# A change to a kernel

A Trainium2 kernel in raw Bass. Each change is traced through the code before it is run; then its result is given, and at the end why.

## The inputs

From the reference program:

~~~python
D_MODEL = 2048
BATCH = 1
SEQ = 128
DEPTH = 1
DEC_BATCH = 1
DEC_SEQ = 512
PAST_LEN = 128
GRID_W = 64
N_MOD = 6
EPS = 1e-6
DN_HEADS = 8
DN_DK = 128
DN_DV = 128
DN_CHUNK = 64
CONV_K = 3
QK_W = DN_HEADS * DN_DK
V_W = DN_HEADS * DN_DV
GM_GROUPS = 8
GM_CH = 128
GM_WIDTH = GM_GROUPS * GM_CH
GM_CHUNK = 128
N_IN = 2 * QK_W + 2 * V_W + 4 * DN_HEADS + 2 * GM_WIDTH + 2 * D_MODEL
PEER_HEADS = 8
PEER_NKEYS = 128
PEER_EXPERTS = PEER_NKEYS * PEER_NKEYS
PEER_DKEY = 256
PEER_TOPK = 16
PEER_TOKEN_BLOCK = 128
kernel_name = "hybrid_deltanet_gmlp_peer_diffusion_step"
_drawn_inputs = setup_inputs
def setup_inputs(seed: int = 0) -> dict:
    key = jax.random.key(seed)
    ks = jax.random.split(key, 32)
    f32 = jnp.float32
    L, D = DEPTH, D_MODEL
    nrm = lambda k, shape, scale: jax.random.normal(k, shape, f32) * scale
    dt = jnp.exp(jax.random.uniform(ks[11], (L, 2, DN_HEADS), f32, np.log(1e-3), np.log(1e-1)))
    return {
        'x_prompt': nrm(ks[0], (BATCH, SEQ, D), 1.0),
        'x_sample': nrm(ks[1], (DEC_BATCH, DEC_SEQ, D), 1.0),
        'state_delta': nrm(ks[2], (DEC_BATCH, DEPTH, 2, DN_HEADS, DN_DK, DN_DV), DN_DK ** -0.5),
        'c': nrm(ks[3], (DEC_BATCH, D), 1.0),
        'c_ctx': nrm(ks[4], (D,), 1.0),
        'w_mod': nrm(ks[5], (L, D, N_MOD * D), D ** -0.5),
        'b_mod': nrm(ks[6], (L, N_MOD * D), 0.02),
        'norm_mix': 1.0 + nrm(ks[7], (L, D), 0.02),
        'w_in': nrm(ks[8], (L, D, N_IN), D ** -0.5),
        'conv_w': nrm(ks[9], (L, CONV_K, 2 * QK_W + V_W), CONV_K ** -0.5),
        'dn_a_log': jnp.log(jax.random.uniform(ks[10], (L, 2, DN_HEADS), f32, 1.0, 16.0)),
        'dn_dt_bias': dt + jnp.log(-jnp.expm1(-dt)),
        'dn_norm': 1.0 + nrm(ks[12], (L, DN_DV), 0.02),
        'gm_norm': 1.0 + nrm(ks[13], (L, GM_WIDTH), 0.02),
        'gm_w_s': nrm(ks[14], (L, GM_GROUPS, GM_CHUNK, GM_CHUNK), GM_CHUNK ** -0.5),
        'gm_b_s': 1.0 + nrm(ks[15], (L, GM_GROUPS, GM_CHUNK), 0.02),
        'w_branch_a': nrm(ks[16], (L, V_W, D), V_W ** -0.5),
        'w_branch_b': nrm(ks[17], (L, GM_WIDTH, D), GM_WIDTH ** -0.5),
        'w_out': nrm(ks[18], (L, D, D), D ** -0.5),
        'norm_ffn': 1.0 + nrm(ks[19], (L, D), 0.02),
        'peer_w_query': nrm(ks[20], (L, D, PEER_HEADS, PEER_DKEY), D ** -0.5),
        'peer_sub_keys': nrm(ks[21], (L, PEER_HEADS, 2, PEER_NKEYS, PEER_DKEY // 2), (PEER_DKEY // 2) ** -0.5),
        'peer_u': nrm(ks[22], (L, PEER_EXPERTS, D), D ** -0.5),
        'peer_v': nrm(ks[23], (L, PEER_EXPERTS, D), PEER_HEADS ** -0.5),
        'norm_final': 1.0 + nrm(ks[24], (D,), 0.02),
    }
def setup_inputs(seed=0):
    import zlib
    import numpy as np
    out = dict(_drawn_inputs(seed))
    spreads = {}
    factors = {'dn_norm': 22.505,
     'gm_norm': 20.016,
     'gm_b_s': 22.832,
     'norm_ffn': 10.89,
     'norm_final': 8.146}
    for name, (base, spread) in spreads.items():
        noise = np.random.default_rng([zlib.crc32(name.encode()), seed]).standard_normal(out[name].shape)
        drawn = base * np.exp(spread * noise) if base else spread * noise
        out[name] = __import__('jax').numpy.asarray(drawn.astype(out[name].dtype))
    for name, factor in factors.items():
        out[name] = (out[name] * factor).astype(out[name].dtype)
    return out
~~~

## The kernel

This version passes the check below. Parts that the changes do not touch are left out, as marked.

~~~python
import math
from contextlib import ExitStack
import numpy as np
import concourse.bass as bass
from concourse import mybir
from concourse.alu_op_type import AluOpType as ALU
ACT = mybir.ActivationFunctionType
AX_X = mybir.AxisListType.X
F32 = mybir.dt.float32
I32 = mybir.dt.int32
U32 = mybir.dt.uint32
P = 128
D = 2048
KD = D // P
# ... lines 15 to 17 left out
H = 8
HD = H * P
# ... lines 20 to 25 left out
LEVELS = 7
# ... lines 27 to 36 left out
DENSE = 224
# ... lines 38 to 40 left out
TOKENS = 8
# ... lines 42 to 48 left out
        self.engine, self.sem, self.count = engine, sem, 0
# ... lines 50 to 57 left out
def after(e, sem, n):
    if n > 0:
        e.wait_ge(sem, n)
def wide(ap, n):
    return ap.unsqueeze(2).to_broadcast([P, ap.shape[1], n])
def over(ap, n):
    return ap.unsqueeze(1).to_broadcast([P, n, ap.shape[1]])
RING, E, HL, C, DD, BG, ARENA = 0, 8192, 12288, 20480, 32768, 41216, 50176
def allocate(nc, ctx):
# ... lines 67 to 84 left out
    t.log_decay = sb("log_decay", [NB, 2 * H])
    t.beg = sb("beg", [NB, 2 * H])
    t.g = sb("g", [NB, 2 * H])
    t.stat = sb("stat", [64])
    t.ps = ctx.enter_context(nc.psum_tensor("ps", [P, 8, COL], F32))
# ... lines 90 to 103 left out
    t.tile_done = t.sem("tile_done")
    t.tiles = 0
# ... lines 106 to 117 left out
    t.rows, t.issued, t.held = 0, 0, 0
# ... lines 119 to 122 left out
    for g, first, nb in ((c, 0, 1), (l, 1, 4), (p, 1, 1), (r, 2, 3)):
        g.cond, g.first, g.nb, g.nt, g.ctx = min(first, 1), first, nb, nb * P, first == 0
# ... lines 125 to 148 left out
    c.more, l.more = C + 3072, BG
# ... lines 150 to 187 left out
def tile_done(e, t, n):
    e.wait_ge(t.tile_done, t.tiles + n + 1)
# ... lines 190 to 257 left out
def mod_store(pool, t, n):
    pool.wait_ge(t.mod_row, n + 1)
    pool.dma_start(t.mod_rows[:, n * COL:(n + 1) * COL], t.mod_line).then_inc(t.mod_out[n % 2], 16)
def mod_feed(pool, t, a, m, store=True):
    if m + 3 < 4 * M_REST:
        mod_load(pool, t, a, m + 3)
    n = m // 4
    if m % 4 == 2:
        after(pool, t.mod_row, n - 1)
        pool.dma_start(t.mod_bias[n % 2], a["b_mod"][:, (n + M_FIRST) * COL:(n + M_FIRST + 1) * COL]
                       .partition_broadcast(2)).then_inc(t.mod_bias_in[n % 2], 16)
    if m % 4 == 3 and n and store:
        mod_store(pool, t, n - 1)
def take(t, counts, slots, base=0, extra=()):
    t.ids = [*range(base, base + slots), *extra]
    out, t.slots, t.held = [], len(t.ids), t.rows
    for n in counts:
        n = min(n, ROWS - t.rows)
        out.append(range(t.rows, t.rows + n))
        t.rows += n
    for e in range(max(t.held, t.issued), t.rows):
        place_row(t, e, t.ids[(e - t.held) % t.slots])
    return out
# ... lines 281 to 330 left out
def use_rows(dve, nc, t, rows):
    for e in rows:
        slot, full, landed = t.place[e]
        dve.wait_ge(full, landed)
        if turns(t, e):
            weigh(dve, nc, t, e)
        use_row(dve, nc, t, e, slot)
# ... lines 338 to 343 left out
def modulation(nc, t, a, block):
    groups = M_FIRST
    tiles = 4 * groups
# ... lines 347 to 372 left out
    def _(act):
# ... lines 374 to 411 left out
        nc.scalar.activation(t.gate_const[:, 0:16], t.gate_const[:, 0:16], ACT.Exp).then_inc(t.init, 1)
    @block.tensor
    def _(pe):
# ... lines 415 to 430 left out
        for n in range(groups):
            after(pe, copied, n - 1)
            for kq in range(4):
                tile_full(pe, t, 4 * n + kq)
                mm = modulate(pe, t.ps[:, n % 2, :], t, 4 * kq, tile_slot(t, 4 * n + kq), kq == 0, kq == 3)
                mm.then_inc(t.tile_done, 1)
# ... lines 437 to 442 left out
    def _(dve):
# ... lines 444 to 472 left out
        for i, out in ((0, t.shift1), (1, t.scale1)):
            nc.vector.tensor_tensor(out[:], t.ps[:, 2, 2 * KD * i:2 * KD * (i + 1)].rearrange("p (k c) -> p k c", c=2),
                                    wide(bias[:, KD * i:KD * (i + 1)], 2), ALU.add).then_inc(biased, 1)
# ... lines 476 to 479 left out
def mixer_input(nc, t, a, block):
# ... lines 481 to 484 left out
    first = (0, 4, 6, 2)
# ... lines 486 to 500 left out
    def _(pe):
        pe.wait_ge(t.normed_done, NB)
        for k in range(KD):
# ... lines 504 to 507 left out
            for b in range(NB):
                out = t.ps[:, first[k % 4], (b - 1) * P:b * P] if b else t.ps[:, first[k % 4] + 1, 0:P]
                mm = pe.transpose(out, x[b][:, k * P:(k + 1) * P], t.ident[:])
            mm.then_inc(turned, 1)
# ... lines 512 to 524 stand in the diff
    q, ks = g.heads[:, 0:8, 0:P], g.heads[:, 8:16, 0:P]
    gate = lambda ap, h, w=1: ap[:, g.first, h:h + w]
    d.first = 20
    def bank(i):
        return t.ps[:, i, :].rearrange("p (h n) -> p h n", h=4)
    def banks(i):
        return t.ps[:, i:i + 2, :].rearrange("p u (h n) -> p (u h) n", h=4)
    def half(ap, u):
        return ap[:, 4 * u:4 * u + 4]
    def on_tensor(pe, n):
        if n == 19:
            pe.wait_ge(t.heads_done, 2 * H)
            pe.wait_ge(t.norm_step, 4 * H)
            pe.wait_ge(t.gates, 10)
# ... lines 539 to 549 left out
        if n == 22:
# ... lines 551 to 553 left out
            mm.then_inc(s["mt_ps"], 1)
    def on_vector(dve, n):
        if n == 20:
            dve.wait_ge(t.masks_in, 16)
            dve.wait_ge(s["er_done"], 1)
# ... lines 559 to 565 left out
            nc.vector.tensor_tensor(tail, banks(4)[:, :, P - 1], gate(t.log_decay, 0, 8),
                                    ALU.subtract).then_inc(s["diff_done"], 1)
        if n == 21:
            dve.wait_ge(s["gram_ps"], 2)
            for u in range(2):
                dve.wait_ge(s["exp_done"], 2 * u + 1)
                for h in range(4 * u, 4 * u + 4):
                    ins = nc.vector.scalar_tensor_tensor(
                        out=m_[:, h], in0=bank(6 + h // 4)[:, h % 4], scalar=gate(t.beta, h), in1=m_[:, h],
                        op0=ALU.mult, op1=ALU.mult)
            ins.then_inc(made, 1)
            dve.wait_ge(made, 1)
            nc.vector.tensor_tensor(m_, m_, over(t.ident[:], H), ALU.add).then_inc(s["m_done"], 1)
# ... lines 579 to 584 stand in the diff
            dve.wait_ge(s["mt_copied"], 2)
            nc.vector.tensor_tensor(xt, mt, over(nmask[:, 1, 0], H), ALU.mult).then_inc(s["x_done"], 1)
    def on_scalar(act, n, used):
        if n == 19:
            act.wait_ge(t.rows_used, used)
            act.wait_ge(s["decay_ps"], 1)
            nc.scalar.activation(qd, banks(4), ACT.Exp).then_inc(s["er_done"], 1)
        if n == 20:
            for u in range(2):
                for i, (ap, scale) in enumerate(((m_, -1.0), (qk, 1.0))):
                    act.wait_ge(s["diff_done"], 2 * u + i + 1)
                    nc.scalar.activation(half(ap, u), half(ap, u), ACT.Exp, scale=scale).then_inc(s["exp_done"], 1)
            act.wait_ge(s["diff_done"], 5)
            nc.scalar.activation(tail, tail, ACT.Exp).then_inc(s["exp_done"], 1)
        if n == 22:
            act.wait_ge(s["mt_ps"], 1)
            for u in range(2):
                nc.scalar.activation(half(mt, u), bank(6 + u), ACT.Copy).then_inc(s["mt_copied"], 1)
    d.on_tensor, d.on_vector, d.on_scalar = on_tensor, on_vector, on_scalar
    return d
def qkv(nc, t, a, g, block):
    nt, nb, ctx = g.nt, g.nb, g.ctx
# ... lines 607 to 612 left out
    blocks = slice(g.first, g.first + nb)
    beta, log_decay, beg, gl = (x[:, blocks, :] for x in (t.beta, t.log_decay, t.beg, t.g))
    consts_in, conv_step, psum_read, silu_done, sq_done, norm_ps, norm_step, qk_done, gates_ps, gates = (
        t.sem("qk_" + n) for n in ("consts_in", "conv_step", "psum_read", "silu_done", "sq_done", "norm_ps", "norm_step",
                                   "qk_done", "gates_ps", "gates"))
    masks_in = t.sem("qk_masks_in")
    t.heads_done, t.values_done, t.columns_read, t.gates, t.masks_in = qk_done, silu_done, psum_read, gates, masks_in
    tiles, normed = 3 * H, 2 * H
    head = None if ctx else first_batch(nc, t, g)
    t.head, t.norm_step = head, norm_step
# ... lines 623 to 629 stand in the diff
    @block.sync
    def _(sp):
# ... lines 632 to 634 left out
        for n in range(4, tiles):
            load_tile(sp, t, a["w_qkv"], n, n)
            if n == 16:
                sp.dma_start(g.d(4096, 2304), a["c_masks"]).then_inc(masks_in, 16)
    @block.gpsimd
# ... lines 640 to 646 stand in the diff
                    nc.gpsimd.tensor_tensor(heads[:, n - 1, :], s[(n - 1) % 2], norm, ALU.mult).then_inc(qk_done, 1)
                if n == 0:
                    pool.wait_ge(t.index_done, 2)
                gather_until(pool, nc, t, a, min(behind[n].stop + (6 if n < head.first - 1 else 2), t.rows))
    @block.tensor
    def _(pe):
# ... lines 653 to 669 left out
        def gate_rows():
            pe.wait_ge(gates, 1)
# ... lines 672 to 675 left out
        def cumsums():
            pe.wait_ge(gates, 7)
# ... lines 678 to 683 left out
        for n in range(tiles):
# ... lines 685 to 689 left out
            project(pe, t.ps[:, n % 4, 0:nt], tile_slot(t, n), h).then_inc(t.tile_done, 1)
# ... lines 691 to 707 left out
    def _(dve):
# ... lines 709 to 726 left out
        def last_product():
            dve.wait_ge(gates, 9)
            nc.vector.tensor_tensor(beg, beg, beta, ALU.mult).then_inc(gates, 1)
        for n in range(tiles):
# ... lines 731 to 741 left out
            if n == q + 2:
                dve.wait_ge(gates_ps, 2)
                nc.vector.tensor_tensor(beg, raw[:, :, 16:32], over(t.gate_const[:, 16:32], nb),
                                        ALU.add).then_inc(gates, 1)
            if n == q + 3:
                dve.wait_ge(gates, 5)
                nc.vector.scalar_tensor_tensor(out=log_decay, in0=beg, scalar=0.0, in1=log_decay, op0=ALU.max,
                                               op1=ALU.add).then_inc(gates, 1)
                dve.wait_ge(gates, 6)
                nc.vector.scalar_tensor_tensor(out=gl, in0=log_decay, scalar=-1.0,
                                               in1=over(t.gate_const[:, 0:16], nb),
                                               op0=ALU.mult, op1=ALU.mult).then_inc(gates, 1)
            if n == q + 7 and not ctx:
                last_product()
            if n == q + 5:
                dve.wait_ge(gates_ps, 3)
                nc.vector.tensor_copy(log_decay, t.ps[:, sums, 0:16 * nb].rearrange("p (b n) -> p b n", b=nb)
# ... lines 759 to 766 stand in the diff
            act.wait_ge(norm_ps, n + 1)
# ... lines 768 to 770 left out
            else:
                nc.scalar.activation(norm, t.ps[:, 4 + n % 2, 0:nt], ACT.Ln, bias=t.eps).then_inc(norm_step, 1)
                act.wait_ge(norm_step, 2 * n + 1)
                nc.scalar.activation(norm, norm, ACT.Exp, scale=-0.5,
                                     bias=t.q_log if n < H else 0.0).then_inc(norm_step, 1)
        for n in range(tiles):
            if ctx and n % 4 == 0 and n:
# ... lines 778 to 783 stand in the diff
                nc.scalar.activation(s[n % 2], y[n % 2], ACT.Silu).then_inc(silu_done, 1)
                act.wait_ge(silu_done, n + 1)
                after(act, norm_ps, n)
                nc.scalar.activation(sq, s[n % 2], ACT.Square).then_inc(sq_done, 1)
# ... lines 788 to 794 stand in the diff
                nc.scalar.activation(beg, log_decay, ACT.Exp).then_inc(gates, 1)
            if n == q + 1:
                act.wait_ge(gates_ps, 1)
                nc.scalar.activation(gate_part, t.ps[:, sums, 0:nt], ACT.Copy).then_inc(gates, 1)
            if n == q + 2:
                act.wait_ge(gates, 2)
                nc.scalar.activation(beta, raw[:, :, 0:16], ACT.Sigmoid)
                nc.scalar.activation(log_decay, beg, ACT.Abs).then_inc(gates, 1)
                act.wait_ge(gates, 3)
                nc.scalar.activation(log_decay, log_decay, ACT.Exp, scale=-1.0).then_inc(gates, 1)
                act.wait_ge(gates, 4)
# ... lines 806 to 814 stand in the diff
    r8 = t.m[:, RING:RING + 8192].rearrange("p (u h n) -> p u h n", u=8, h=H)
    pms, m_, mt, lev, rhs = [r8[:, 0], r8[:, 6]], *(r8[:, i] for i in (1, 2, slice(3, 5), 5))
    e8 = t.m[:, E:E + 4096].rearrange("p (u h n) -> p u h n", u=4, h=H)
    more = t.m[:, g.more:g.more + 5 * HD].rearrange("p (u h n) -> p u h n", u=5, h=H)
    kd, vn = e8[:, 0], e8[:, 1]
    head = None if ctx else t.head
    qd, qk = [e8[:, 2], e8[:, 3]], [more[:, 0], r8[:, 7]]
    x_, xt = [more[:, 1], more[:, 2]], [more[:, 3], more[:, 4]]
    nmask = g.d(4096, 1792).rearrange("p (r l n) -> p r l n", r=2, l=LEVELS)
# ... lines 824 to 826 left out
    tail = t.stat[:, 0:8]
    h_part = t.m[:, HL + D:HL + 4 * D]
    h_out, h_in = t.sem("dn_h_out"), t.sem("dn_h_in")
    loads = 0 if ctx else 2 * nb - 1
    behind = take(t, [4] * loads, 3, 6)
    def bank(i):
        return t.ps[:, i, :].rearrange("p (h n) -> p h n", h=4)
    def banks(i):
        return t.ps[:, i:i + 2, :].rearrange("p u (h n) -> p (u h) n", h=4)
    def half(ap, u):
        return ap[:, 4 * u:4 * u + 4]
# ... lines 838 to 844 left out
        return 12 * n + (0, 2, 4, 8, 10, 11, 12)[k]
# ... lines 846 to 857 stand in the diff
    def _(sp):
        if not ctx:
            sp.dma_start(t.h_rows, h_part).then_inc(h_out, 16)
        if ctx:
            sp.wait_ge(s["batch_done"], 1)
            sp.dma_start(a["new_state"][0].rearrange("h d e -> d h e"), st).then_inc(s["state_out"], 16)
# ... lines 864 to 870 stand in the diff
        if not ctx:
            sp.wait_ge(t.rows_used, behind[-1].stop)
            sp.dma_start(h_part, t.h_rows).then_inc(h_in, 16)
# ... lines 874 to 876 left out
        sp.wait_ge(s["vn_ps"], 4 * nb)
# ... lines 878 to 884 stand in the diff
            sp.wait_ge(s["state_out"], 32)
    @block.gpsimd
    def _(pool):
        def masked(n, r, k):
# ... lines 889 to 908 stand in the diff
            pool.wait_ge(s["seen_scaled"], n + 1)
# ... lines 910 to 933 stand in the diff
    def _(pe):
        def products(out, lhs, rhs):
            for h in range(H):
                mm = pe.matmul(bank(out + h // 4)[:, h % 4], lhs[:, h], rhs(h), start=True, stop=True)
            return mm
        def turned(out, ap):
            for h in range(H):
                mm = pe.transpose(bank(out + h // 4)[:, h % 4], ap[:, h], t.ident[:])
            return mm
        def half_products(out, u, lhs, rhs):
            for h in range(4 * u, 4 * u + 4):
                mm = pe.matmul(bank(out + u)[:, h % 4], lhs[:, h], rhs[:, h], start=True, stop=True)
            return mm
# ... lines 947 to 963 left out
        def decays(n, r, j, b):
            after(pe, s["vtok_read"] if ctx else s["seen_scaled"], n)
            for h in range(H):
                cum = t.log_decay[:, g.first + b, 8 * r + h:8 * r + h + 1]
                mm = pe.transpose(bank(h // 4)[:, h % 4], cum.to_broadcast([P, P]), t.ident[:])
            mm.then_inc(s["decay_ps"], 1)
        def corner_products(u, lhs, rhs, r):
            rows, cols = slice(64 * (1 - r), 64 * (1 - r) + 64), slice(64 * r, 64 * r + 64)
            for h in range(4 * u, 4 * u + 4):
                mm = pe.matmul(bank(4 + u)[rows, h % 4, cols], lhs[:, h, rows], rhs[:, h, cols], start=True, stop=True,
# ... lines 974 to 981 left out
        def seen_by_keys(n, r, j, b):
            ks = tokens(heads[:, 8:16], b)
            pe.wait_ge(s["state_in"], 16 * (r + 1))
            pe.wait_ge(s["vtok_read"], n + 1)
# ... lines 986 to 992 stand in the diff
            q, ks = tokens(heads[:, 0:8], b), tokens(heads[:, 8:16], b)
            pe.wait_ge(s["diff_done"], 5 * n + 5)
            products(0, ks, lambda h: q[:, h]).then_inc(s["kq_ps"], 1)
        def turn_m(n, r, j, b):
            pe.wait_ge(s["m_done"], n + 1)
# ... lines 998 to 1008 stand in the diff
                mm = half_products(4, u, lhs, x_[n % 2])
            else:
                mm = paired_products(4, u, lhs, x_[n % 2])
            mm.then_inc(s["p_ps"], 1)
        def outputs_out(n, u):
            if 0 < n <= nb:
                pe.wait_ge(s["o_copied"], 2 * (n - 1) + u + 1)
            elif n:
                pe.wait_ge(s["o_read"], 2 * (n - 1 - nb) + u + 1)
# ... lines 1018 to 1038 left out
        def levels(n, r, j, b):
# ... lines 1040 to 1045 left out
            for k in range(1, LEVELS):
                if k < LEVELS - 1:
                    left_products(n, r, k)
                right_products(n, r, k)
                if k < LEVELS - 1:
# ... lines 1051 to 1058 stand in the diff
                if n + 1 < 2 * nb:
                    if k == 3:
                        decays(n + 1, *order[n + 1])
                    if k in (4, 5):
                        gram(n + 1, *order[n + 1], halves=(k - 4,))
        def finish(n, r, j, b):
            if n + 1 < 2 * nb:
                scores_of(n + 1, *order[n + 1])
# ... lines 1067 to 1071 left out
            for u in range(2):
                half_products(2, u, xt[n % 2], vn if ctx else rhs).then_inc(s["vn_ps"], 1)
            if n + 1 < 2 * nb:
                turn_m(n + 1, *order[n + 1])
            if not ctx:
                pe.wait_ge(s["qd_done"], n + 1)
            for u in range(2):
                pe.wait_ge(s["vn_copied"], 2 * n + u + 1)
                for h in range(4 * u, 4 * u + 4):
                    if not ctx:
                        pe.matmul(bank(2 + u)[:, h % 4], qd[n % 2][:, h], st[:, h], start=True, stop=False)
# ... lines 1083 to 1097 stand in the diff
        for n, at in enumerate(order):
            levels(n, *at)
            finish(n, *at)
    @block.vector
    def _(dve):
        step = Chain(dve, s["x_step"])
        def gate(ap, r, b, u, w):
            return ap[:, g.first + b, 8 * r + u:8 * r + u + w]
        def differences(n, u, r, j, b):
            dve.wait_ge(s["decay_ps"] if ctx else s["er_done"], n + 1)
# ... lines 1108 to 1117 left out
        def strict(n, u, r, j, b):
            dve.wait_ge(s["gram_ps"], 2 * n + u + 1)
            dve.wait_ge(s["exp_done"], 5 * n + 2 * u + 1)
            for h in range(4 * u, 4 * u + 4):
                ins = nc.vector.scalar_tensor_tensor(
                    out=m_[:, h], in0=bank(6 + h // 4)[:, h % 4], scalar=gate(t.beta, r, b, h, 1),
                    in1=m_[:, h], op0=ALU.mult, op1=ALU.mult)
            step.sig(ins)
            if u:
                step.sync()
                nc.vector.tensor_tensor(m_, m_, over(t.ident[:], H), ALU.add).then_inc(s["m_done"], 1)
# ... lines 1129 to 1134 stand in the diff
        def second_factor(n, r, j, b):
            dve.wait_ge(s["mt_copied"], 2 * n + 2)
            nc.vector.tensor_tensor(xt[n % 2], mt, over(nmask[:, 1 - r, 0], H), ALU.mult).then_inc(s["x_done"], 1)
        def level(n, r, k):
# ... lines 1139 to 1144 left out
            after(dve, s["xt_done"], 6 * n + k - 1)
            side = slice(0, P) if k < LEVELS - 1 else slice(64 * r, 64 * r + 64)
# ... lines 1147 to 1153 stand in the diff
            for u in range(2):
                strict(0, u, *order[0])
            first_factor(0, *order[0])
            second_factor(0, *order[0])
        for n, at in enumerate(order):
            r, j, b = at
            rows = behind[n] if n < loads else range(0)
            for k in range(1, LEVELS):
                level(n, r, k)
                if k == 1:
# ... lines 1164 to 1172 stand in the diff
                    use_rows(dve, nc, t, rows[0:1])
                elif n + 1 < 2 * nb:
                    if k < 6:
                        differences(n + 1, k - 4, *order[n + 1])
                    if k > 4:
                        strict(n + 1, k - 5, *order[n + 1])
            if n + 1 < 2 * nb:
                first_factor(n + 1, *order[n + 1])
                use_rows(dve, nc, t, rows[1:2])
                second_factor(n + 1, *order[n + 1])
            if r:
                dve.wait_ge(s["o_copied"], 2 * nb)
                for u in range(2):
# ... lines 1186 to 1198 stand in the diff
        def root(n):
            act.wait_ge(s["decay_ps"], n + 1)
            nc.scalar.activation(qd[n % 2], banks(0), ACT.Exp).then_inc(s["er_done"], 1)
        def exponents(n, u):
            for i, (ap, scale) in enumerate(((m_, -1.0), (qk[n % 2], 1.0))):
                act.wait_ge(s["diff_done"], 5 * n + 2 * u + i + 1)
                nc.scalar.activation(half(ap, u), half(ap, u), ACT.Exp, scale=scale).then_inc(s["exp_done"], 1)
            if u:
                act.wait_ge(s["diff_done"], 5 * n + 5)
# ... lines 1208 to 1214 stand in the diff
        def copy_products(n, r, k):
            if k < 3:
                for u in range(2):
                    act.wait_ge(s["p_ps"], 12 * n + 2 * (k - 1) + u + 1)
                    nc.scalar.activation(half(pms[k % 2], u), bank(4 + u), ACT.Copy).then_inc(s["p_copied"], 1)
            elif k < LEVELS - 1:
                act.wait_ge(s["p_ps"], 12 * n + 2 * k)
                for q in range(2 ** (5 - k)):
                    c = mask_column(k, q, r)
                    nc.scalar.activation(groups(pms[k % 2], k, q, r), groups(banks(4), k, q, r), ACT.Copy,
# ... lines 1225 to 1245 left out
        for n, (r, j, b) in enumerate(order):
# ... lines 1247 to 1257 left out
            for u in range(2):
                act.wait_ge(s["vn_ps"], 2 * n + u + 1)
                nc.scalar.activation(half(vn, u), bank(2 + u), ACT.Copy).then_inc(s["vn_copied"], 1)
            if n + 1 < 2 * nb:
                transposed(n + 1)
            if r == 0:
                for u in range(2):
                    act.wait_ge(s["o_ps"], 2 * n + u + 1)
                    nc.scalar.activation(half(o_all[:, b], u), bank(2 + u), ACT.Copy).then_inc(s["o_copied"], 1)
def branches(nc, t, a, g, block):
    nt, nb, ctx, h, o = g.nt, g.nb, g.ctx, g.h, g.o_all
# ... lines 1269 to 1279 left out
    (gm_in, o_step, o_root, oT_ps, oT_read, z_read, o_staged, vg_bank, vg_done, vg_step, mix_ps, mix_read, u_read) = (
        t.sem("br_" + n) for n in ("gm_in", "o_step", "o_root", "oT_ps", "oT_read", "z_read", "o_staged", "vg_bank",
# ... lines 1282 to 1288 stand in the diff
        for n in range(4, H):
# ... lines 1290 to 1299 left out
        for n in range(4):
            load_tile(sp, t, a["w_ga_r"], 2 * H + 8 + n, n)
    @block.gpsimd
    def _(pool):
        pool.wait_ge(t.batch_done, 2 * nb)
        nc.gpsimd.memset(bs_rows, 0.0).then_inc(bs_zero, 1)
        if not ctx:
            gather_rows(pool, nc, t, a, [range(t.held, t.held)], 0)
        pool.wait_ge(o_step, 2 * nb + 2)
        for n in range(H):
# ... lines 1310 to 1312 left out
            if ctx:
                if n in (5, 7):
                    mod_feed(pool, t, a, m0 + n // 2 - 2)
# ... lines 1316 to 1324 left out
    def _(pe):
# ... lines 1326 to 1339 left out
        for n in range(H):
            after(pe, z_read, n - 3)
            if n == 0 and not ctx:
                pe.wait_ge(t.h_in, 16)
            tile_full(pe, t, n)
            project(pe, t.ps[:, n % 4, 0:nt], tile_slot(t, n), h).then_inc(t.tile_done, 1)
            turn(n)
        for c in range(2):
            for kq in range(4):
# ... lines 1349 to 1361 left out
                mm.then_inc(t.tile_done, 1)
        for n in range(H):
# ... lines 1364 to 1367 left out
            project(pe, t.ps[:, n % 4, 0:nt], tile_slot(t, H + 8 + n), h).then_inc(t.tile_done, 1)
# ... lines 1369 to 1371 left out
                mod_sum(pe, t, m0 // 4 + n // 2)
        mix(H - 1)
    @block.vector
    def _(dve):
        dve.wait_ge(t.batch_done, 2 * nb)
        for b in range(nb):
            if b:
                dve.wait_ge(o_step, 2 * b)
            flat = o[:, b].rearrange("p h n -> p (h n)")
# ... lines 1381 to 1453 left out
def merge(nc, t, a, g, block):
    nt, nb, ctx, h, merged = g.nt, g.nb, g.ctx, g.h, g.merged
# ... lines 1456 to 1459 left out
    behind = take(t, [0] * KD if ctx else [2] * 5 + [1] * 9 + [0, 0] if nb == 1 else [10] * (KD - 3) + [8, 0, 0], 5)
# ... lines 1461 to 1486 left out
    def _(pe):
        if joined:
            pe.wait_ge(t.u_read, H)
        for n in range(KD):
            for s, (x, chunks) in enumerate(((h, KD), (on, H), (h, KD), (gm, H))):
# ... lines 1492 to 1497 left out
                project(pe, t.ps[:, 4 * (n % sets) + s, 0:nt], tile_slot(t, 4 * n + s), x,
                        chunks).then_inc(t.tile_done, 1)
# ... lines 1500 to 1507 left out
    def _(act):
# ... lines 1509 to 1512 left out
        if nb == 1:
            act.dma_start(g.x[:, 0], a["x"][0] if ctx else t.x_rows[g.first]).then_inc(ahead, 16)
# ... lines 1515 to 1549 left out
def merge_one(nc, t, a, g, block):
    ctx, h, merged = g.ctx, g.h, g.merged
    sig = [t.m[:, E + i * COL:E + (i + 1) * COL] for i in range(2)]
    row_part, other = t.m[:, E + 2 * COL:E + 3 * COL], t.m[:, E + 3 * COL:E + 4 * COL]
    behind = take(t, [0] * 16 if ctx else [2] * 5 + [1] * 9 + [0, 0], 5)
# ... lines 1555 to 1582 left out
    def _(pe):
# ... lines 1584 to 1591 left out
        for c in range(4):
            for s, (x, tiles) in enumerate(((h, 4), (g.on, 2), (h, 4), (g.gm, 2))):
# ... lines 1594 to 1596 left out
                for kq in range(tiles):
# ... lines 1598 to 1602 left out
                    mm.then_inc(t.tile_done, 1)
# ... lines 1604 to 1610 left out
    def _(act):
# ... lines 1612 to 1617 left out
        act.dma_start(g.x[:, 0], a["x"][0] if ctx else t.x_rows[g.first]).then_inc(ahead, 16)
# ... lines 1619 to 1659 left out
def output_projection(nc, t, a, g, block):
    nb, ctx, merged, x = g.nb, g.ctx, g.merged, g.x
# ... lines 1662 to 1667 left out
    behind = take(t, [12, 4, 4, 4, 4, 4, 3, 2, 0, 0, 0, 0, 0] if last else [0] * (4 * nb + 1), 4)
# ... lines 1669 to 1718 left out
    def _(act):
# ... lines 1720 to 1727 left out
        if last:
            for b in range(nb):
                act.dma_start(x[:, b], t.x_rows[g.first + b]).then_inc(x2_in, 16)
# ... lines 1731 to 1755 left out
    def _(pe):
        if last:
            pe.wait_ge(t.part_step, KD)
        def part_products(c, kq, b):
# ... lines 1760 to 1766 left out
            if b == nb - 1:
                mm.then_inc(t.tile_done, 1)
# ... lines 1769 to 1845 left out
def expert_input(nc, t, a, g, block):
    nb, x, h2t, rows_in, h2_done = g.nb, g.x, g.h2t, t.rows_in, t.h2_done
# ... lines 1848 to 1850 left out
    def _(act):
        t.root(act, nb - 1)
        for b in range(nb):
            act.dma_start(t.x_rows[g.first + b], x[:, b]).then_inc(t.x_spilled, 16)
# ... lines 1855 to 1875 left out
def scores(nc, t, a, g, block):
    nb, nt, ctx, h2t = g.nb, g.nt, g.ctx, g.h2t
# ... lines 1878 to 1908 left out
    tiles = 2 * H
    q_banks, s_first, s_banks = (2, 2, 4) if nb == 3 else (4, 4, 2 if ctx else 4)
    m0 = 6 * H
    behind = take(t, [12, 3, 3, 2, 3, 3, 3, 2, 0] if nb == 3 else [0 if ctx else 4] + [0] * H, 4 if nb == 3 else 3)
# ... lines 1913 to 1962 left out
    def _(pe):
# ... lines 1964 to 1974 left out
        for n in range(tiles):
            after(pe, query_done, n - q_banks + 1)
            tile_full(pe, t, n)
            project(pe, t.ps[:, n % q_banks, 0:nt], tile_slot(t, n), h2t).then_inc(t.tile_done, 1)
# ... lines 1979 to 1991 left out
    def soften(act):
        act.wait_ge(exp_done, 1)
        nc.scalar.activation(g.best, g.best, ACT.Exp).then_inc(exp_done, 1)
# ... lines 1995 to 2015 left out
    def _(dve):
# ... lines 2017 to 2038 left out
        def route(h):
# ... lines 2040 to 2070 left out
            first, second = spot_f[:, 0:n5], spot_f[:, n5:2 * n5]
# ... lines 2072 to 2109 left out
        dve.wait_ge(t.x_spilled, 16 * (NB - 1 + g.first + nb))
# ... lines 2111 to 2126 left out
        nc.vector.tensor_tensor(flat, flat, wide(total, TOPK), ALU.subtract).then_inc(exp_done, 1)
# ... lines 2128 to 2136 left out
def experts(nc, t, a, block):
# ... lines 2138 to 2157 left out
    kept = t.m[:, C + 8192:C + 8192 + KD * DENSE].rearrange("p (c n) -> p c n", n=DENSE)
# ... lines 2159 to 2169 left out
    slot_of, fill, before, last_in, fills = [], [], [], [None] * 4, [0] * 4
# ... lines 2171 to 2197 left out
    behind = take(t, counts, 4)
# ... lines 2199 to 2204 left out
    def _(sp):
        for n in range(4 * HALF):
            if n < 3:
                sp.wait_ge(t.tile_done, base - 3 + n)
# ... lines 2209 to 2224 left out
        for k, rows in enumerate(behind):
# ... lines 2226 to 2233 left out
    def _(pe):
# ... lines 2235 to 2244 left out
        def gates(h, g):
# ... lines 2246 to 2331 left out
    def _(act):
        def gelu(h, s):
            n = settled(h, s)
            bank = t.ps[:, u_banks[h][s % 2], 0:DENSE]
# ... lines 2336 to 2357 left out
        def keep(i):
            for c in range(8 * i, 8 * i + 8):
# ... lines 2360 to 2363 left out
                nc.scalar.activation(kept[:, c], t.ps[:, bank_of[0][c], 0:DENSE], ACT.Copy).then_inc(kept_done, 1)
        def fold(i):
            first, w = passes[1][i]
            act.wait_ge(keys_kept, 3)
            for c in range(first, first + w):
                if c < first + w - 1:
                    act.wait_ge(bank_done, 14 + c + 1 - i)
                else:
                    act.wait_ge(tile, 3 * HALF + 4 * (first + w))
# ... lines 2373 to 2404 left out
        def store(i):
# ... lines 2406 to 2472 left out
    def _(dve):
        def hot(h, g):
# ... lines 2475 to 2479 left out
            elif n == 0:
                dve.wait_ge(keys_kept, 3)
                dve.wait_ge(aux_in, 32)
                dve.wait_ge(t.tile_done, base)
# ... lines 2484 to 2490 left out
        def gate(h, s):
            g = group_at[h].get(s - 1)
            if g is not None:
                bank = t.ps[:, 2 + g % 2, :].rearrange("p (u i) -> p i u", u=TOKENS)
# ... lines 2495 to 2498 left out
                nc.vector.tensor_copy(cols[:, s:HALF], bank[:, s:HALF]).then_inc(gated, 1)
# ... lines 2500 to 2642 left out
        for first, n in PASSES[h]:
# ... lines 2644 to 2651 left out
def constants():
# ... lines 2653 to 2656 left out
    for level in range(LEVELS):
        b = 2 ** level
        half = (i // b) % 2
# ... lines 2660 to 2680 left out
    rows, cols = enc(tokens // 64).astype(np.float32), enc(tokens % 64).astype(np.float32)
# ... lines 2682 to 2731 left out
~~~

## The check

Each version is built for the chip and then run in the instruction-level simulator with its race detector on. The run must end, and the outputs must be finite and agree with the reference within bounds. A version can fail by a data race, a semaphore race, a deadlock, NaN or inf, wrong values, a read of memory that it has not written, or a refusal by the build. The simulator fills memory that was never written with NaN and refuses most reads of bytes that still belong to an earlier tile.

## Change 1, to the kernel above

~~~diff
--- before.py
+++ after.py
@@ -512,13 +512,13 @@
 def first_batch(nc, t, g):
     d = Store()
     names = ("decay_ps", "gram_ps", "kq_ps", "mt_ps", "er_done", "diff_done", "exp_done", "m_done", "tok_done", "x_done",
-             "mt_copied")
+             "mt_copied", "first_masked")
     d.s = s = {n: t.sem("dn_" + n) for n in names}
     made = t.sem("dn_strict_made")
     e8 = t.m[:, E:E + 4096].rearrange("p (u h n) -> p u h n", u=4, h=H)
     more = t.m[:, g.more:g.more + 5 * HD].rearrange("p (u h n) -> p u h n", u=5, h=H)
     m_, mt, qk, qd, x_, xt = e8[:, 1], more[:, 2], more[:, 0], e8[:, 2], more[:, 1], more[:, 3]
-    d.mt = mt
+    d.mt, d.first_level = mt, more[:, 4]
     nmask = g.d(4096, 1792).rearrange("p (r l n) -> p r l n", r=2, l=LEVELS)
     above, below = g.d(5888, P), g.d(6144, P)
     tail = t.stat[:, 0:8]
@@ -579,6 +579,8 @@
             dve.wait_ge(s["m_done"], 1)
             nc.vector.tensor_tensor(x_, m_, over(nmask[:, 0, 0], H), ALU.mult)
         if n == 22:
+            dve.wait_ge(s["mt_ps"], 1)
+            nc.vector.tensor_tensor(d.first_level, banks(6), over(nmask[:, 1, 1], H), ALU.mult).then_inc(s["first_masked"], 1)
             dve.wait_ge(s["exp_done"], 5)
             dve.wait_ge(s["kq_ps"], 1)
             nc.vector.tensor_tensor(qk, banks(4), qk, ALU.mult).then_inc(s["tok_done"], 1)
@@ -623,7 +625,7 @@
     if ctx:
         behind = take(t, [0] * tiles, 6)
     else:
-        behind = take(t, [2] + [5, 4] * 3 + [5, 5, 4] * 4 + [5], 6) + take(t, [3, 3, 2, 0], 0, extra=(2, 3))
+        behind = take(t, [2] + [5, 4] * 3 + [5, 5, 4] * 4 + [5], 6) + take(t, [3, 2, 1, 0], 0, extra=(2, 3))
         head_rows = behind[head.first - 1].stop
     q, sums, raws = (18, 5, 4) if ctx else (4, 6, 7)
     raw = t.ps[:, raws, 0:32 * nb].rearrange("p (b n) -> p b n", b=nb)
@@ -640,7 +642,9 @@
     def _(pool):
         for n in range(tiles):
             if ctx:
-                mod_feed(pool, t, a, n)
+                if n % 4 == 3 and n > 4:
+                    mod_store(pool, t, n // 4 - 1)
+                mod_feed(pool, t, a, n, store=False)
             else:
                 if 1 <= n <= normed:
                     pool.wait_ge(norm_step, 2 * n)
@@ -759,8 +763,6 @@
                                       ).then_inc(gates, 1)
         if ctx:
             mod_finish(dve, nc, t, tiles // 4 - 1)
-        if ctx:
-            last_product()
     @block.scalar
     def _(act):
         def root(n):
@@ -778,6 +780,8 @@
                 mod_copy(act, nc, t, n // 4 - 1)
             if 1 <= n <= normed:
                 root(n - 1)
+            if head and n == 22:
+                head.on_scalar(act, n, head_rows)
             act.wait_ge(psum_read, n + 1)
             if n < normed:
                 after(act, qk_done, n - 1)
@@ -788,7 +792,7 @@
             else:
                 nc.scalar.activation(heads[:, n, :], y[n % 2], ACT.Silu).then_inc(silu_done, 1)
             gelu_rows(act, nc, t, behind[n])
-            if head:
+            if head and n != 22:
                 head.on_scalar(act, n, head_rows)
             if n == q + 6 and not ctx:
                 act.wait_ge(gates, 8)
@@ -806,9 +810,6 @@
                 nc.scalar.activation(log_decay, log_decay, ACT.Ln, bias=1.0).then_inc(gates, 1)
         if ctx:
             mod_copy(act, nc, t, tiles // 4 - 1)
-        if ctx:
-            act.wait_ge(gates, 8)
-            nc.scalar.activation(beg, log_decay, ACT.Exp).then_inc(gates, 1)
     t.tiles += tiles
 def deltanet(nc, t, a, g, block):
     nb, ctx, heads, o_all = g.nb, g.ctx, g.heads, g.o_all
@@ -846,12 +847,16 @@
     s = {n: head.s[n] if head and n in head.s else t.sem("dn_" + n) for n in (
         "decay_ps", "gram_ps", "kq_ps", "ktok_ps", "vtok_ps", "mt_ps", "p_ps", "left_ps", "right_ps", "seen_ps", "vn_ps",
         "o_ps", "s_ps",
-        "state_scaled", "qd_done", "level_masked", "rhs_done",
+        "state_scaled", "qd_done", "first_masked", "level_masked", "rhs_done",
         "diff_done", "m_done", "tok_done", "vtok_read", "ktok_read", "x_done", "xt_done", "x_step", "o_read", "batch_done",
         "er_done", "exp_done", "mt_copied", "p_copied", "p_cleared", "seen_scaled", "vn_copied", "o_copied",
         "state_out", "state_in")}
     t.h_in, t.batch_done = h_in, s["batch_done"]
     order = [(r, j, j if r == 0 else nb - 1 - j) for r in range(2) for j in range(nb)]
+    def keeps(n):
+        return ctx or (n + 1) % nb > 0
+    def kept(n):
+        return n if ctx else n - n // nb
     def tokens(ap, b):
         return ap[:, :, b * P:(b + 1) * P]
     @block.sync
@@ -864,7 +869,7 @@
         for r in range(2):
             if not ctx:
                 if r:
-                    sp.wait_ge(s["batch_done"], nb * r)
+                    sp.wait_ge(s["o_ps"], 2 * nb)
                 else:
                     sp.wait_ge(t.rows_used, behind[0].start)
                 sp.dma_start(st, a["state"][r].rearrange("h d e -> d h e")).then_inc(s["state_in"], 16)
@@ -878,7 +883,7 @@
         load_tile(sp, t, a["w_z"], 2, 2)
         sp.wait_ge(s["o_ps"], 4 * nb)
         load_tile(sp, t, a["w_z"], 3, 3)
-        sp.wait_ge(s["s_ps"], 4 * nb)
+        sp.wait_ge(s["s_ps"], 2 * kept(2 * nb))
         if ctx:
             sp.wait_ge(s["batch_done"], 2)
             sp.dma_start(a["new_state"][1].rearrange("h d e -> d h e"), st).then_inc(s["state_out"], 16)
@@ -889,20 +894,20 @@
             after(pool, s["p_ps"], 12 * (n - 1) + 2 * k)
             nc.gpsimd.tensor_tensor(lev[:, k % 2], mt if n or ctx else head.mt, over(nmask[:, 1 - r, k], H),
                                     ALU.mult).then_inc(s["level_masked"], 1)
-        def first_levels(n, r, j, b):
+        def second_level(n, r, j, b):
             pool.wait_ge(s["mt_copied"], 2 * n + 2)
-            masked(n, r, 1)
             masked(n, r, 2)
         def scale_state(n, r, j, b):
             last = P - 1 if r == 0 else 0
-            after(pool, s["batch_done"], n)
+            after(pool, s["batch_done"], kept(n))
             if j == 0:
                 pool.wait_ge(s["state_in"], 16 * (r + 1))
             pool.wait_ge(s["er_done"], n + 1)
             nc.gpsimd.tensor_tensor(st2, st, qd[n % 2][:, :, last:last + 1].to_broadcast([P, H, P]),
                                     ALU.mult).then_inc(s["state_scaled"], 1)
         def scale_queries(n, r, j, b):
-            pool.wait_ge(s["state_scaled"], n + 1)
+            pool.wait_ge(s["er_done"], n + 1)
+            after(pool, s["state_scaled"], kept(n + 1))
             nc.gpsimd.tensor_tensor(qd[n % 2], qd[n % 2], tokens(heads[:, 0:8], b), ALU.mult).then_inc(s["qd_done"], 1)
         def join_rhs(n):
             pool.wait_ge(s["vtok_read"], n + 1)
@@ -910,24 +915,25 @@
             nc.gpsimd.tensor_tensor(rhs, vn, rhs, ALU.subtract).then_inc(s["rhs_done"], 1)
         pool.wait_ge(t.masks_in, 16)
         if head:
+            pool.wait_ge(t.tile_done, t.tiles - 1)
+        second_level(0, *order[0])
+        if head:
             pool.wait_ge(t.tile_done, t.tiles)
-        first_levels(0, *order[0])
         if loads:
             pool.wait_ge(h_out, 16)
             gather_until(pool, nc, t, a, behind[0].start + 2)
         for n, at in enumerate(order):
-            if not ctx:
+            if not ctx and keeps(n):
                 scale_state(n, *at)
             if n < loads:
                 gather_until(pool, nc, t, a, behind[n].start + 3)
-            if not ctx:
-                join_rhs(n)
             if n < loads:
                 gather_until(pool, nc, t, a, behind[n].start + 4)
             if not ctx:
+                join_rhs(n)
                 scale_queries(n, *at)
             if n + 1 < 2 * nb:
-                first_levels(n + 1, *order[n + 1])
+                second_level(n + 1, *order[n + 1])
             if n + 1 < loads:
                 gather_until(pool, nc, t, a, behind[n + 1].start + 2)
     @block.tensor
@@ -986,7 +992,7 @@
             products(0, ks, lambda h: st[:, h]).then_inc(s["seen_ps"], 1)
         def gram(n, r, j, b, halves=(0, 1)):
             ks = tokens(heads[:, 8:16], b)
-            after(pe, s["ktok_read"], n)
+            after(pe, s["ktok_read"], kept(n))
             for u in halves:
                 half_products(6, u, ks, ks).then_inc(s["gram_ps"], 1)
         def scores_of(n, r, j, b):
@@ -998,11 +1004,12 @@
             turned(6, m_).then_inc(s["mt_ps"], 1)
         def sub_products(n, r, k, u):
             if k < 3:
-                pe.wait_ge(s["level_masked"], 2 * n + k)
+                pe.wait_ge(s["first_masked"] if k == 1 else s["level_masked"], n + 1)
             pe.wait_ge(s["x_done"], 6 * n + k) if k > 1 else pe.wait_ge(s["tok_done"], n + 1)
             if k > 1:
                 pe.wait_ge(s["p_copied"], copies(n, k - 1))
-            lhs = lev[:, k % 2] if k < 3 else mt if n or ctx else head.mt
+            first = lev[:, 1] if n or ctx else head.first_level
+            lhs = first if k == 1 else lev[:, 0] if k == 2 else mt if n or ctx else head.mt
             if k == LEVELS - 1:
                 mm = corner_products(u, lhs, x_[n % 2], r)
             elif k == 1:
@@ -1051,8 +1058,9 @@
                     for u in range(2):
                         sub_products(n, r, k + 1, u)
                 if k == 1:
-                    after(pe, s["batch_done"], n)
+                    after(pe, s["batch_done"], kept(n))
                     pe.wait_ge(s["mt_copied"], 2 * n + 2)
+                if k == 1 and keeps(n):
                     turned(6, tokens(heads[:, 8:16], b)).then_inc(s["ktok_ps"], 1)
                 if k == 2 and not ctx:
                     seen_by_keys(n, r, j, b)
@@ -1083,15 +1091,17 @@
                     mm = pe.matmul(bank(2 + u)[:, h % 4], qk[n % 2][:, h], vn[:, h], start=ctx, stop=True)
                 mm.then_inc(s["o_ps"], 1)
                 if n + 1 < 2 * nb:
+                    pe.wait_ge(s["first_masked"], n + 2)
                     pe.wait_ge(s["mt_copied"], 2 * n + 3 + u)
-                half_products(6, u, kd, vn).then_inc(s["s_ps"], 1)
+                if keeps(n):
+                    half_products(6, u, kd, vn).then_inc(s["s_ps"], 1)
         if ctx:
             pe.wait_ge(t.heads_done, 2 * H)
             pe.wait_ge(t.columns_read, 3 * H)
-            pe.wait_ge(t.gates, 10)
+            pe.wait_ge(t.gates, 8)
+            decays(0, *order[0])
             pe.wait_ge(t.mod_copied, 6)
             pe.wait_ge(t.mod_row, 6)
-            decays(0, *order[0])
             gram(0, *order[0])
             scores_of(0, *order[0])
             turn_m(0, *order[0])
@@ -1129,6 +1139,8 @@
         def first_factor(n, r, j, b):
             dve.wait_ge(s["m_done"], n + 1)
             nc.vector.tensor_tensor(x_[n % 2], m_, over(nmask[:, r, 0], H), ALU.mult)
+            dve.wait_ge(s["mt_ps"], n + 1)
+            nc.vector.tensor_tensor(lev[:, 1], banks(6), over(nmask[:, 1 - r, 1], H), ALU.mult).then_inc(s["first_masked"], 1)
             dve.wait_ge(s["exp_done"], 5 * n + 5)
             dve.wait_ge(s["kq_ps"], n + 1)
             nc.vector.tensor_tensor(qk[n % 2], banks(0), qk[n % 2], ALU.mult).then_inc(s["tok_done"], 1)
@@ -1147,7 +1159,7 @@
             cols = changed(xt[n % 2], k, 1 - r)[side]
             nc.vector.tensor_tensor(cols, cols, compact(3, k)[side], ALU.add).then_inc(s["xt_done"], 1)
         if ctx:
-            dve.wait_ge(t.gates, 10)
+            dve.wait_ge(t.gates, 8)
             dve.wait_ge(t.masks_in, 16)
             for u in range(2):
                 differences(0, u, *order[0])
@@ -1164,9 +1176,12 @@
                     dve.wait_ge(s["vtok_ps"], n + 1)
                     nc.vector.tensor_tensor(vn, banks(0), wide(gate(t.beta, r, b, 0, 8), P),
                                             ALU.mult).then_inc(s["vtok_read"], 1)
+                    if 0 < n <= loads:
+                        use_rows(dve, nc, t, behind[n - 1][2:3])
                 elif k == 2:
-                    dve.wait_ge(s["ktok_ps"], n + 1)
-                    nc.vector.tensor_tensor(kd, banks(6), wide(tail, P), ALU.mult).then_inc(s["ktok_read"], 1)
+                    if keeps(n):
+                        dve.wait_ge(s["ktok_ps"], kept(n) + 1)
+                        nc.vector.tensor_tensor(kd, banks(6), wide(tail, P), ALU.mult).then_inc(s["ktok_read"], 1)
                     if 0 < n <= loads:
                         use_rows(dve, nc, t, behind[n - 1][3:])
                 elif k == 3:
@@ -1186,13 +1201,14 @@
                     out = half(o_all[:, b], u)
                     dve.wait_ge(s["o_ps"], 2 * n + u + 1)
                     nc.vector.tensor_tensor(out, out, bank(2 + u), ALU.add).then_inc(s["o_read"], 1)
-            use_rows(dve, nc, t, rows[2:3])
-            dve.wait_ge(s["s_ps"], 2 * n + 2)
+            if not keeps(n):
+                continue
+            dve.wait_ge(s["s_ps"], 2 * kept(n) + 2)
             if ctx:
                 after(dve, s["state_out"], 16 * r)
                 nc.vector.tensor_copy(st, banks(6)).then_inc(s["batch_done"], 1)
             else:
-                dve.wait_ge(s["state_scaled"], n + 1)
+                dve.wait_ge(s["state_scaled"], kept(n) + 1)
                 nc.vector.tensor_tensor(st, st2, banks(6), ALU.add).then_inc(s["batch_done"], 1)
     @block.scalar
     def _(act):
@@ -1208,7 +1224,7 @@
                 nc.scalar.activation(tail, tail, ACT.Exp).then_inc(s["exp_done"], 1)
         def transposed(n):
             act.wait_ge(s["mt_ps"], n + 1)
-            after(act, s["level_masked"], 2 * n)
+            after(act, s["level_masked"], n)
             after(act, s["p_ps"], 12 * n)
             for u in range(2):
                 nc.scalar.activation(half(mt, u), bank(6 + u), ACT.Copy).then_inc(s["mt_copied"], 1)
@@ -1282,7 +1298,7 @@
                                    "vg_done", "vg_step", "mix_ps", "mix_read", "u_read"))
     t.u_read, t.mix_read = u_read, mix_read
     m0 = 3 * H
-    behind = take(t, [0] * (2 * H + 1) if ctx else [5, 4] * (H // 2) + [34] + [5] * (H - 2) + [4, 0], 4)
+    behind = take(t, [0] * (2 * H + 1) if ctx else [5, 4] * (H // 2) + [36] + [5] * (H - 2) + [4, 0], 4)
     z_behind, vg_behind, u_behind = behind[0:H], behind[H], behind[H + 1:]
     @block.sync
     def _(sp):
~~~

### Trace

1. The hunks in order.
 - `first_batch`: new semaphore `first_masked`; new buffer `d.first_level = more[:, 4]`.
 - Its `on_vector`, n == 22: DVE reads `banks(6)` (banks 6 and 7) and writes `first_level`.
 - `qkv`: row counts `[3, 3, 2, 0]` become `[3, 2, 1, 0]` on slots 2 and 3. For ctx, `mod_store` moves ahead of `mod_feed`. The ctx `last_product` and the Exp of `beg` go. ScalarE's n == 22 copy is issued earlier.
 - `deltanet`: `keeps` and `kept` are added. The state DMA waits on `o_ps`. `s_ps`, `batch_done`, `state_scaled` and `ktok_read` are counted by `kept`. `first_levels` becomes `second_level`. The `join_rhs`, `rows[2:3]` and `decays(0)` positions move. `gates` 10 becomes 8 for ctx. DVE makes `lev[:, 1]`. State work is skipped where `keeps(n)` is false.
 - `branches`: `[34]` becomes `[36]`.

2. Is `first_level` free at n == 22? For group l it is BG + 4096 to BG + 5120. The placement of row slots is left out, so suppose it lies in slot 2. The second `take` has ids [2, 3]. Its six rows take slots 2, 3, 2 at n = 20, then 3, 2 at n = 21, then 3 at n = 22. The last slot-2 row is used by DVE at n = 21, before the write at n = 22, and later rows take ids 6 to 8. With the old counts, slot 2 was still in use at n = 22. The new counts answer the concern even under that layout. PE reads the buffer only after `first_masked` 1. Its next writer, `xt[1]` at n = 1, follows `mt_copied` 4, hence `turn_m(1)`, which PE runs after that read.

3. Row totals: 8 becomes 6 in `qkv` and 34 becomes 36 in `branches`, so the sum is unchanged.

4. Ctx `mod_store`: the old code stored at m = 7, 11, 15, 19, 23 with n // 4 - 1 = 0 to 4. The new guard gives the same five. At m = 7 it waits for `mod_row` 1 before load 10 is issued. Four mod tiles make a group, and loads up to 9 are already out. No missing load blocks it.

5. Ctx gates. The increments are the gate copy 1, add 2, Abs 3, Exp 4, Ln 5, the two `scalar_tensor_tensor` 6 and 7, and the cumulative copy 8. Both users now wait for 8. `beg` enters the keys-against-state path, which ctx does not run (`if k == 2 and not ctx`). `decays(0)` writes banks 0 and 1, whose projections are read by `columns_read` 24. `gram` on banks 6 and 7 still follows the mod waits. This closes.

6. `first_masked` in the steady state. DVE's `first_factor(n + 1)` waits for `mt_ps` n + 2. PE posts that in `finish(n)` from `turn_m(n + 1)`, which needs only `m_done` n + 2, already posted by `strict` at k = 6. PE then waits for `first_masked` n + 2 before reusing bank 6. There is no cycle. `lev[:, 1]` was last read at k = 1 of n, whose products DVE has consumed.

7. Do the two readers of banks 6 and 7 meet? DVE's mask and ScalarE's `nc.scalar.activation(half(mt, u), bank(6 + u), ACT.Copy)` both start on `mt_ps`, and no printed wait orders them. The Trainium skill's PSUM page says two engines on one bank and quadrant at once collide, reads against reads included. That is a hardware hazard whenever they overlap. They are two reads, so neither value depends on their order; whether the check reports it depends on its treatment of reads. It stays open as a possible fault.

8. Pool order for group l. At iteration n, gather `start + 4` needs slot of row `start`, used at DVE k = 3, which needs no `rhs`. `join_rhs` afterwards is needed only in PE `finish(n)`. The tail gather for n + 1 needs row `start + 2`, now used at k = 1 of n + 1. `second_level(n + 1)` precedes that gather in Pool order, and the printed k = 1 work asks Pool for nothing later. The wait at the top of `level` is left out. No cycle shows here.

9. `keeps` for l, nb = 4: false at n = 3 and n = 7. `kept(n)` for n = 0 to 8 is 0, 1, 2, 2 at n = 0, 1, 2, 3 if n // nb were already 1.

10. Step 9 is wrong: n // 4 is 0 for n = 3, so `kept(3)` = 3, `kept(4)` = 3, `kept(5)` = 4, `kept(7)` = 6 and `kept(8)` = 6. Then:
 - `scale_state(4)` waits for `batch_done` 3, posted at n = 0, 1, 2.
 - `scale_queries(3)` waits for `state_scaled` 3, already there.
 - DVE at n = 4 waits for `s_ps` 8, the eighth of pairs 0, 1, 2, 4.
 - `gram(4)` waits for `ktok_read` 3.
 - The final sp wait for `s_ps` is 12, six pairs.
 Inside `deltanet` the counts meet.

11. State reload: `sp.wait_ge(s["o_ps"], 2 * nb)` is 8, reached when PE ends n = 3. PE's reads of `st` precede it; the n = 2 DVE write and the Pool read behind it precede PE's `batch_done` 3 wait. This closes. For `vn` at n = 4, DVE waits for `vtok_ps` 5; PE produces that after the n = 3 products, and the skill's TensorE page says matmuls complete in program order.

12. Who else waits on `batch_done`? `deltanet` sets `t.h_in, t.batch_done = h_in, s["batch_done"]`. `branches` is outside the changed waits and keeps `pool.wait_ge(t.batch_done, 2 * nb)` and, on DVE, `dve.wait_ge(t.batch_done, 2 * nb)`. For ctx that is 2, and n = 0 and 1 both post. For l it is 8.

 The only increments are the two at the end of DVE's loop, now behind `if not keeps(n): continue`. They run at n = 0, 1, 2, 4, 5, 6, giving 6.

13. Could the missing two come from elsewhere? A value left by ctx would make 8, but `deltanet` uses absolute thresholds from zero on its semaphores (`s["decay_ps"], n + 1`), so each call must start at 0. Could `branches` run with r, where 2 * 3 = 6? The outputs of r's batches include n = 6, whose post was the old seventh, so a threshold of 6 would not have covered them; p with 2 is worse. The old 8 matches l exactly. The call site is left out, but only l fits.

14. Thus DVE and Pool halt at the top of `branches` for l: DVE never begins the `o` normalisation, Pool never clears `bs_rows`. PE and the output depend on them, so the run cannot end.

15. Forecast. The unreachable wait, 6 against 8, is certain on every schedule. The unordered reads of banks 6 and 7 occur earlier but count only if the detector reports read against read. A deadlock at the entry of `branches` ranks first.

Verdict before the run: it deadlocks (chance of passing: 5 in 100).

### Result

The version failed with a data race.

~~~text
PsumBankConflict: PSUM bank conflict (core 0): Activation READ(ps) and the earlier DVE READ(ps) both use PSUM bank 6, partitions 0-31, and nothing orders them: the earlier instruction is DVE instruction #190 and engine Activation is only synchronized with DVE instructions through #188.
Prior Instruction I-2717 : DVE TensorTensor wait:S[dn_mt_ps]>=1 out=[dt.float32@arena_sb_set+4096:[[50176, 128], [1, 1024]]] in=[dt.float32@ps_set+3072:[[4096, 128], [1, 1024]], dt.float32@arena_sb_set+37888:[[50176, 128], [0, 8], [1, 128]]] op=AluOpType.mult  update:S[dn_first_masked]++1
Current Instruction I-2861 : ACT Activation wait:S[dn_mt_ps]>=1 out=[dt.float32@arena_sb_set+2048:[[50176, 128], [1, 512]]] in=[dt.float32@ps_set+3072:[[4096, 128], [1, 512]], 0, 1, 0] func=ActivationFunctionType.Copy  update:S[dn_mt_copied]++1
~~~

## Trying a fix

Step 7: DVE I-2717 and Activation I-2861 read bank 6 after the same `dn_mt_ps` 1; Activation knows DVE only through #188, not #190. `first_factor` repeats the slip. DVE should wait for `mt_copied`. Step 12's six posts against 8 need mending too; `o_read` reaches 8.

~~~diff
--- before.py
+++ after.py
@@ -580,5 +580,5 @@
             nc.vector.tensor_tensor(x_, m_, over(nmask[:, 0, 0], H), ALU.mult)
         if n == 22:
-            dve.wait_ge(s["mt_ps"], 1)
+            dve.wait_ge(s["mt_copied"], 2)
             nc.vector.tensor_tensor(d.first_level, banks(6), over(nmask[:, 1, 1], H), ALU.mult).then_inc(s["first_masked"], 1)
             dve.wait_ge(s["exp_done"], 5)
@@ -852,5 +852,5 @@
         "er_done", "exp_done", "mt_copied", "p_copied", "p_cleared", "seen_scaled", "vn_copied", "o_copied",
         "state_out", "state_in")}
-    t.h_in, t.batch_done = h_in, s["batch_done"]
+    t.h_in, t.batch_done = h_in, s["batch_done"] if ctx else s["o_read"]
     order = [(r, j, j if r == 0 else nb - 1 - j) for r in range(2) for j in range(nb)]
     def keeps(n):
@@ -1140,5 +1140,5 @@
             dve.wait_ge(s["m_done"], n + 1)
             nc.vector.tensor_tensor(x_[n % 2], m_, over(nmask[:, r, 0], H), ALU.mult)
-            dve.wait_ge(s["mt_ps"], n + 1)
+            dve.wait_ge(s["mt_copied"], 2 * n + 2)
             nc.vector.tensor_tensor(lev[:, 1], banks(6), over(nmask[:, 1 - r, 1], H), ALU.mult).then_inc(s["first_masked"], 1)
             dve.wait_ge(s["exp_done"], 5 * n + 5)
~~~

Both mask reads now follow both ScalarE copies, and PE still waits for `first_masked` before reusing bank 6. No cycle appears: DVE already needed the same `mt_copied` counts shortly afterwards, and the copies do not need `tok_done`. For l, `o_read` posts two per reverse batch, reaching 2 * nb = 8 after the last output add; ctx keeps `batch_done`. Left-out waits in `level` and `branches`, or a further hidden fault, remain the main risk. Chance of passing: 77 in 100.

The patched version passed the check.

The run confirms the patched version, though not each hunk alone, and not on a chip. "`first_factor` repeats the slip" has the places reversed: outputs at +4096 and +2048 are `lev[:, 1]` and `mt` of `deltanet`, so the message is group c's first batch, and `first_batch` is the repeat. The patch cures both, giving up the overlap of the mask with the two copies.

## Why change 1 failed

The Trainium skill's PSUM page decides it: two engines on one bank and quadrant collide, reads against reads included. Before the change only ScalarE read these banks at this stage; Pool built level 1 from the SBUF copy `mt`, after `mt_copied`. A chip meets the fault whenever the two reads overlap: the run ends with error 1004 and the readers get mostly wrong data.

The second fault, found by arithmetic and not shown by a run, has its own rule: a wait must not ask for more posts than are left once some of them are skipped.

The trace in hindsight. Step 7 found the pair and the rule, then said "They are two reads, so neither value depends on their order" and left it open. The PSUM page it cited says that colliding readers mostly get wrong data, and the result shows that the check reports such an unordered pair as a data race. Step 7 should have closed as a fault. Step 15 repeated the error by making it conditional on the detector.

Step 15 did say that the reads occur earlier, but still ranked the deadlock first: the conflict already arises in c's first batch, ahead of `branches` for l.

Step 12's count holds by arithmetic: six posts of `batch_done` against 8. The hang is likely but was not shown, since the run stopped earlier; the call of `branches` and some of its other waits are left out of the print. The patched version does not have it: for l, `t.batch_done` is there `o_read`, which `if r` raises by two per batch over four batches, to 8; ctx keeps `batch_done` and its two posts. Step 9's count was wrong and step 10 corrected it.

To carry over. When a change gives a second engine an access to a PSUM bank, a read or a write, look for waits that order it against every other engine's access to the same quadrants of that bank, reads included. A shared producer semaphore releases both readers and orders neither.
